# A change to a kernel

A Trainium2 kernel in raw Bass for eight cores. Each change is traced through the code before it is run; then its result is given, and at the end why.

## The inputs

From the reference program:

~~~python
D_MODEL = 1024
BATCH = 1
SEQ = 1024
DEPTH = 1
CHUNK = 64
Q_BLOCK = 128
MEM_LEN = 256
POOL_WIDTH = D_MODEL
POOL_WINDOWS = (2, 4, 8, 16)
POOL_GROUPS = len(POOL_WINDOWS)
POOL_GROUP_DIM = POOL_WIDTH // POOL_GROUPS
DIFF_HEADS = 8
DIFF_HEAD_DIM = 64
DIFF_WIDTH = DIFF_HEADS * 2 * DIFF_HEAD_DIM
LAMBDA_INIT_BASE = 0.8
LAMBDA_INIT_AMP = 0.6
LAMBDA_INIT_RATE = 0.3
REL_BUCKETS = 32
REL_MAX_DIST = 128
CROSS_HEADS = 4
CROSS_HEAD_DIM = D_MODEL // CROSS_HEADS
D_FF = 4 * D_MODEL
IN_WIDTH = POOL_WIDTH + 3 * DIFF_WIDTH
EPS = 1e-6
NEG_INF = -1e30
kernel_name = "hybrid_pool_diffattn_gated_encoder"
_drawn_inputs = setup_inputs
def setup_inputs(seed: int = 0) -> dict:
    key = jax.random.key(seed)
    ks = jax.random.split(key, 32)
    f32 = jnp.float32
    def nrm(k, shape, fan_in):
        return jax.random.normal(k, shape, f32) * (fan_in ** -0.5)
    def gain(k, shape):
        return 1.0 + 0.05 * jax.random.normal(k, shape, f32)
    L = DEPTH
    return {
        "x": jax.random.normal(ks[0], (BATCH, SEQ, D_MODEL), f32),
        "mem": jax.random.normal(ks[1], (BATCH, MEM_LEN, D_MODEL), f32),
        "norm_mix_g": gain(ks[2], (L, D_MODEL)),
        "w_in": nrm(ks[3], (L, D_MODEL, IN_WIDTH), D_MODEL),
        "w_pool_group": nrm(ks[4], (L, POOL_GROUPS, POOL_GROUP_DIM, POOL_GROUP_DIM), POOL_GROUP_DIM),
        "pool_scale": gain(ks[5], (L, POOL_WIDTH)),
        "w_a_proj": nrm(ks[6], (L, POOL_WIDTH, D_MODEL), POOL_WIDTH),
        "lambda_q1": 0.1 * jax.random.normal(ks[7], (L, DIFF_HEAD_DIM), f32),
        "lambda_k1": 0.1 * jax.random.normal(ks[8], (L, DIFF_HEAD_DIM), f32),
        "lambda_q2": 0.1 * jax.random.normal(ks[9], (L, DIFF_HEAD_DIM), f32),
        "lambda_k2": 0.1 * jax.random.normal(ks[10], (L, DIFF_HEAD_DIM), f32),
        "subln_g": gain(ks[11], (L, 2 * DIFF_HEAD_DIM)),
        "rel_bias": 0.1 * jax.random.normal(ks[12], (REL_BUCKETS, DIFF_HEADS), f32),
        "w_b_proj": nrm(ks[13], (L, DIFF_WIDTH, D_MODEL), DIFF_WIDTH),
        "w_gate": nrm(ks[14], (L, D_MODEL, 2 * D_MODEL), D_MODEL),
        "b_gate": 0.01 * jax.random.normal(ks[15], (L, 2 * D_MODEL), f32),
        "w_out": nrm(ks[16], (L, D_MODEL, D_MODEL), D_MODEL),
        "norm_cross_g": gain(ks[17], (L, D_MODEL)),
        "norm_mem_g": gain(ks[18], (L, D_MODEL)),
        "w_cq": nrm(ks[19], (L, D_MODEL, D_MODEL), D_MODEL),
        "w_ckv": nrm(ks[20], (L, D_MODEL, 2 * D_MODEL), D_MODEL),
        "w_co": nrm(ks[21], (L, D_MODEL, D_MODEL), D_MODEL),
        "norm_mlp_g": gain(ks[22], (L, D_MODEL)),
        "w_ff1": nrm(ks[23], (L, D_MODEL, D_FF), D_MODEL),
        "w_ff2": nrm(ks[24], (L, D_FF, D_MODEL), D_FF),
        "final_norm_g": gain(ks[25], (D_MODEL,)),
    }
def setup_inputs(seed=0):
    import zlib
    import numpy as np
    out = dict(_drawn_inputs(seed))
    spreads = {}
    factors = {'lambda_k1': 200.0,
     'lambda_q2': 8.0,
     'lambda_k2': 8.0,
     'subln_g': 2.698,
     'b_gate': 8.0,
     'norm_cross_g': 8.0,
     'norm_mem_g': 8.0,
     'lambda_q1': 64.0,
     'norm_mlp_g': 6.488}
    for name, (base, spread) in spreads.items():
        noise = np.random.default_rng([zlib.crc32(name.encode()), seed]).standard_normal(out[name].shape)
        drawn = base * np.exp(spread * noise) if base else spread * noise
        out[name] = __import__('jax').numpy.asarray(drawn.astype(out[name].dtype))
    for name, factor in factors.items():
        out[name] = (out[name] * factor).astype(out[name].dtype)
    return out
~~~

## The kernel

This version passes the check below. Parts that the changes do not touch are left out, as marked.

~~~python
from contextlib import ExitStack
import numpy as np
import concourse.bass as bass
import concourse.mybir as mybir
F32 = mybir.dt.float32
F32R = mybir.dt.float32r
ALU = mybir.AluOpType
ACT = mybir.ActivationFunctionType
AX = mybir.AxisListType
CORES = 8
P = 128
S = 1024
# ... lines 13 to 16 left out
HEADS = 8
# ... lines 18 to 22 left out
GROUPS = 4
# ... lines 24 to 31 left out
SPLIT_AHEAD = {"u cols": 4, "mixed": 4, "h cross": 4, "co": 3, "h mlp": 3, "cv": 6, "cross scores": 4, "cross probs": 4,
               "up": 3, "down": 4}
# ... lines 34 to 37 left out
C_X, C_OWN, C_MEM, C_H1, C_H2, C_H3, C_SUB = 0, 8, 10, 12, 14, 16, 18
NSTAT = C_SUB + HEADS
UNITS = []
FIRST = {}
UNIT = {}
PLAN = []
DONE = {}
NEEDS = []
LAST_READ = {}
RAW = []
SPLIT = []
# ... lines 49 to 53 left out
def _units(job, matrix, row, col, row_tiles, count):
    FIRST[job] = len(UNITS)
    for j in range(count):
        UNIT[job, j] = len(UNITS)
        UNITS.append((matrix, row + j * row_tiles * P, col, row_tiles))
def _pair(name, matrix):
    FIRST[(name, 0)] = len(UNITS)
    for i, j in PAIR:
        UNIT[(name, i), j] = len(UNITS)
        UNITS.append((matrix, 2 * j * P, i * HALF, 2))
def _place(what, bank=None, high=False):
    if bank is None:
# ... lines 66 to 69 left out
    _highs[bank] += high
def _step(*step, units=()):
    PLAN.append(step)
    DONE[step] = len(PLAN)
    for u in units:
        LAST_READ[u] = len(PLAN)
    NEEDS.append(max([NEEDS[-1] if NEEDS else 0] + [u + 1 for u in units]))
def _transposes(*what, bank=None, high=True):
    if bank is None:
        bank = 6 + _turn[1] % 2
        _turn[1] += 1
    _place(what, bank, high)
    _step(*what)
def _schedule():
# ... lines 84 to 102 left out
    def ck_units(c):
        _units(("ck", c), "w_ckv", 0, c * CDH, 4, 2)
    ck_units(0)
    ck_units(1)
    for g in range(GROUPS):
# ... lines 108 to 116 left out
    _pair("cq", "w_cq")
    for i in range(2):
        wide(("cv", i), "w_ckv", 0, D + i * HALF)
    _pair("co", "w_co")
    _pair("up", "w_ff1")
    for i in range(2, D_FF // HALF):
        wide(("up", i), "w_ff1", 0, i * HALF)
    for i in range(2):
        wide(("down", i), "w_ff2", 0, i * HALF, D_FF // (2 * P))
    def ck_steps(c, lo=0, hi=2, banks=(None, None)):
        if lo == 0:
            for d in range(2):
                _place(("ck", c, d), banks[d], high=True)
        for j in range(lo, hi):
            _step("ck", c, j, units=[FIRST[("ck", c)] + j])
# ... lines 132 to 134 left out
    def k_part(h, half, part):
        if part == 0:
            _place(("k", h, half), half, high=True)
        _step("k", h, half, part, units=[FIRST[("k", h)]])
    def v_job(pair, j):
        _place(("v", pair, j), 2 + j % 2 if pair == 0 else j % 2, high=True)
        _step("v", pair, j, units=[FIRST[("v", pair)], FIRST[("v", pair)] + 1])
    def gate_steps(part):
        if part % 2 == 0:
            _place(("gate", part // 2), 2)
        for j in range(2):
            _step("gate", part, j, units=[FIRST[("gate", part, j)]])
# ... lines 147 to 173 left out
    for i in range(4):
        _transposes("mem", i, bank=(6, 7, 2, 6)[i], high=False)
# ... lines 176 to 179 left out
    for h in range(HEADS):
        last = h == HEADS - 1
        _place(("scores", h, 0), 4)
        _step("scores", h, 0)
# ... lines 184 to 187 left out
        _place(("scores", h, 1), 4)
        _step("scores", h, 1)
# ... lines 190 to 200 left out
        _place(("attend", h), 1 if last else 3)
        _step("attend", h)
# ... lines 203 to 212 left out
    def u_steps(i):
        _place(("u", i))
        for g in (2 * i, 2 * i + 1):
            for j in range(2):
                _step("u", g, j, units=[FIRST[("u", g)] + j])
    def two(name, after={}, banks=(None, None)):
        for i in range(2):
            _place((name, i), banks[i])
        for n, (i, j) in enumerate(PAIR):
            linear(name, i, lo=j, hi=j + 1)
            if n in after:
                after[n]()
# ... lines 225 to 233 left out
    for i in range(2):
        _place(("mix", i))
        _step("mix", i, units=[FIRST[("mix", i)]])
# ... lines 237 to 248 left out
    for i in range(2):
        _transposes("h cross", i)
    ck_steps(3, lo=1)
    two("cq")
    _transposes("cq cols", 0)
    def cv_part(i, lo, hi):
        if lo == 0:
            for t in range(2):
                _place(("cv", i, t), high=True)
        linear("cv", i, lo=lo, hi=hi)
    cv_part(0, 0, 1)
    _transposes("cq cols", 1)
    cv_part(0, 1, 4)
    for i in range(2):
        _place(("cross scores", i), 4 + i)
        _step("cross scores", i)
    cv_part(1, 0, 1)
    for i in range(2):
        _transposes("cross probs", i)
    cv_part(1, 1, 2)
    for i in range(2):
        _place(("cross out", i))
    _step("cross out", 0)
    cv_part(1, 2, 3)
    _transposes("cross cols", 0)
    cv_part(1, 3, 4)
    two("co", {1: lambda: _step("cross out", 1), 2: lambda: _transposes("cross cols", 1),
               6: lambda: _transposes("h mlp", 0)}, (4, 5))
    two("up", {1: lambda: _transposes("h mlp", 1)})
    _transposes("ff", 0)
    for i in range(2, D_FF // HALF):
        _place(("up", i))
        linear("up", i)
        _transposes("ff", i - 1)
    for i in range(2):
        _place(("down", i))
        linear("down", i, lo=0, hi=4)
        if i == 0:
            _transposes("ff", D_FF // HALF - 1)
        linear("down", i, lo=4, hi=16)
_schedule()
def _slots(pools):
    used = {}
    result = []
    for u in range(len(UNITS)):
        slots = [(used.get(slot, -1), slot, step) for count0, count, first, last, step in pools
                 if first <= u < last for slot in range(count0, count0 + count)]
        before, slot, step = min(slots, key=lambda s: s[:2])
        result.append((slot, before, DONE[step] if step else 0))
# ... lines 298 to 303 stand in the diff
    (5, 2, FIRST["ck", 1] + 1, END, ("gate", HEADS - 1, 1)),
    (7, 1, FIRST["b", 1], END, ("heads", 1)),
    (8, 2, FIRST["ck", 3], END, ("merged", 1)),
    (10, 4, FIRST["b", 0], FIRST["cv", 0] + 4, ("attend", HEADS - 1)),
    (14, 4, FIRST["up", 0] + 2, END, ("cv", 1, 3)),
]
SPLIT_POOLS = [
    (0, 4, 0, END, None),
    (4, 4, FIRST["b", 0] + 2, FIRST["up", 0] + 8, ("u", GROUPS - 1, 1)),
    (8, 2, FIRST["up", 0], END, ("cross scores", 1)),
    (10, 2, FIRST["up", 0], END, ("cross out", 1)),
]
RAW_SLOTS = sum(p[1] for p in RAW_POOLS)
RAW = [(slot, ("unit", before) if before >= 0 else ("step", step) if step else None)
       for slot, before, step in _slots(RAW_POOLS)]
LOADS = [sum(RAW[v][0] == RAW[u][0] for v in range(u + 1)) for u in range(len(UNITS))]
SPLIT = [(slot, LAST_READ[before] if before >= 0 else step) for slot, before, step in _slots(SPLIT_POOLS)]
def build(nc, t, out):
    ctx = ExitStack()
    with ctx:
        origin = (nc.sbuf_base + 63) // 64 * 64
        def at(name, shape, offset, dt=F32):
# ... lines 326 to 328 left out
            assert origin + offset + n <= nc.sbuf_top, name
# ... lines 330 to 334 left out
        PM = at("scores", [P, 2, S], 88 * KB)
# ... lines 336 to 354 left out
        PL = at("pooled", [P, GROUPS, KT, P], 0)
        PLL = at("pooled_lo", [P, GROUPS, KT, P], 0, F32R)
        PLH = at("pooled_hi", [P, GROUPS, KT, P], 16 * KB, F32R)
# ... lines 358 to 378 left out
        def keep(name, shape, dt=F32):
            nonlocal o
# ... lines 381 to 393 left out
        WR = [keep(f"w_raw_{i}", [P, KT * P]) for i in range(4)]
        WH = [keep(f"w_hi_{i}", [P, KT * P], F32R) for i in range(4)]
        WL = [keep(f"w_lo_{i}", [P, KT * P], F32R) for i in range(4)]
        for start, count in ((0, 4), (48 * KB, 2), (64 * KB, 2)):
            for i in range(count):
                WH.append(at(f"w_hi_{len(WH)}", [P, KT * P], start + i * slot_bytes, F32R))
# ... lines 400 to 422 left out
        ROWS = keep("rows", [P, 4 * DH + GROUPS * HALO])
# ... lines 424 to 426 left out
        for start, count in ((offset_of["own_t"], 1), (offset_of["own_t_hi"], 2), (offset_of["attn_out"], 1),
                             (offset_of["gates"], 2), (64 * KB, 4), (32 * KB, 4)):
            for i in range(count):
                WR.append(at(f"w_raw_{len(WR)}", [P, KT * P], start + i * slot_bytes))
        TABLE = at("bias_table", [32, BL + HEADS], shared)
        OH, TBL = TABLE[:, 0:BL], TABLE[:, BL:]
        BR = at("bias_rows", [HEADS, BL], shared + 4 * (BL + HEADS))
        assert 4 * (BL + HEADS) + 4 * BL <= 12 * KB
        MTS = at("mem_t_staged", [P, KT, MEM], shared)
        PB = at("pooled_staged", [P, 2, KT // 2 * P], shared + 8 * KB)
        row_scratch = nc.dram_tensor("row_scratch", (HEADS, BL), F32, kind="Internal").ap()
        pooled_scratch = nc.dram_tensor("pooled_scratch", (P, GROUPS * KT * P), F32, kind="Internal").ap()
        mem_scratch = nc.dram_tensor("mem_scratch", (P, KT * MEM), F32, kind="Internal").ap()
        banks = [ctx.enter_context(nc.psum_tensor(f"bank{b}", [P, HALF], F32)) for b in range(4)]
        SC = ctx.enter_context(nc.psum_tensor("score_banks", [P, 2 * HALF], F32))
        TP = ctx.enter_context(nc.psum_tensor("transpose_banks", [P, 2 * HALF], F32))
        PS = [b[:, :] for b in banks] + [SC[:, 0:HALF], SC[:, HALF:], TP[:, 0:HALF], TP[:, HALF:]]
        def sem(name):
            return ctx.enter_context(nc.semaphore(name))
        tensor_done = sem("tensor_done")
        bank_hi = [sem(f"bank_hi_{b}") for b in range(8)]
# ... lines 448 to 453 stand in the diff
        x_loaded = [sem(f"x_loaded_{i}") for i in range(KT)]
        x_hi = sem("x_hi")
        x_lo = sem("x_lo")
        x_squared = sem("x_squared")
        x_summed = sem("x_summed")
        x_root = sem("x_root")
        x_rstd = sem("x_rstd")
        x_diagonals = sem("x_diagonals")
        k_scaled = sem("k_scaled")
        columns_loaded = sem("columns_loaded")
        table_loaded = sem("table_loaded")
        rows_loaded = sem("rows_loaded")
        mask_loaded = sem("mask_loaded")
        mask_set = sem("mask_set")
        bias_stored = sem("bias_stored")
        bias_loaded = sem("bias_loaded")
        bias_ready = sem("bias_ready")
        gate_bias_loaded = sem("gate_bias_loaded")
        mem_loaded = sem("mem_loaded")
# ... lines 473 to 499 left out
        pooled_lo = [sem(f"pooled_lo_{g}") for g in range(GROUPS)]
# ... lines 501 to 507 left out
        NORMS = ["own", "mem", "subln", "h1", "h2", "h3"]
        NORM = {n: i + 1 for i, n in enumerate(NORMS)}
        SQUARES = ["own", "halo", ("mem", 0), ("mem", 1)] + [("head", h) for h in range(HEADS)]
        SQUARES += [(n, i) for n in ("h1", "h2", "h3") for i in range(2)]
        SQUARED = {n: i + 1 for i, n in enumerate(SQUARES)}
        SCALED = {n: i + 1 for i, n in enumerate([(n, i) for n in ("mixed", "h cross", "h mlp") for i in range(2)])}
        def in_sbuf(*what):
            bank, n, _ = BANK[what]
            return bank_free[bank], n + 1
# ... lines 517 to 521 left out
        def split_before_bias(h):
            return NEEDS[DONE["scores", h, 1] - 1] + 3
        block = ctx.enter_context(nc.Block())
        def unit_view(slot, u):
            return slot[:].rearrange("p (k n) -> p k n", k=UNITS[u][3])
        def mem_low(engine, waits, i):
            ks = slice(4 * i, 4 * i + 4)
            waits.wait_ge(mem_hi, i + 1)
            engine.tensor_tensor(MNL[:, ks, :], MT[:, ks, :], MNH[:, ks, :].bitcast(F32),
                                 ALU.subtract).then_inc(mem_lo[i], 1)
        def pooled_low(engine, waits, g):
            waits.wait_ge(pooled_hi, g + 1)
            engine.tensor_tensor(PLL[:, g], PL[:, g], PLH[:, g].bitcast(F32), ALU.subtract).then_inc(pooled_lo[g], 1)
        @block.sync
        def _(sp):
            def load_units(lo, hi):
                for u in range(lo, hi):
                    matrix, row, col, row_tiles = UNITS[u]
                    w = t[matrix]
                    src = w[row:row + row_tiles * P, col:col + KT * P // row_tiles]
                    slot, after = RAW[u]
                    if after:
                        kind, n = after
# ... lines 545 to 548 left out
                    sp.dma_start(unit_view(WR[slot], u),
                                 src.rearrange("(k p) n -> p k n", p=P)).then_inc(w_loaded[slot], 16)
# ... lines 551 to 564 left out
            for i in range(3):
                sp.wait_ge(*in_sbuf("bias rows", i))
            sp.dma_start(row_scratch, BR[:]).then_inc(bias_stored, 16)
            sp.wait_ge(tensor_done, DONE["own", 2])
            sp.dma_start(MASK[:], t["front_mask"].partition_broadcast(P)).then_inc(mask_loaded, 16)
            sp.wait_ge(bias_stored, 16)
            def load_bias(h):
                if h:
                    sp.wait_ge(*in_sbuf("scores", h - 1, 1))
                src = row_scratch[h:h + 1, 0:1]
                sp.dma_start(BT[:], bass.AP(src.tensor, src.offset, [[1, P], [1, S]])).then_inc(bias_loaded, 16)
            def store_pooled(n):
                half, g = divmod(n, GROUPS)
# ... lines 578 to 591 left out
            load_units(11, split_before_bias(0))
# ... lines 593 to 595 left out
            for i in range(4):
                sp.wait_ge(*in_sbuf("mem", i))
# ... lines 598 to 600 left out
            for h in range(1, HEADS):
                if h > 1:
                    load_bias(h)
                loaded = split_before_bias(h - 1)
                if h == HEADS - 1:
                    load_units(loaded, loaded + 2)
                    loaded += 2
                    sp.wait_ge(tensor_done, DONE["k", h, 0, 1])
# ... lines 609 to 611 left out
                    for i in range(2):
                        sp.wait_ge(pooled_stored[i], 16 * GROUPS)
                    sp.dma_start(PL[:].rearrange("p g k c -> p (g k c)"), pooled_scratch).then_inc(pooled_loaded, 16)
                load_units(loaded, split_before_bias(h))
            sp.wait_ge(k_scaled, 2 * HEADS)
            sp.dma_start(H[:], t["x_own"][0:P, :]).then_inc(residual_loaded, 16)
            load_units(split_before_bias(HEADS - 1), FIRST["out", 0])
            sp.wait_ge(tensor_done, DONE["attend", HEADS - 1])
            sp.dma_start(FG[:], t["final_norm_g"].partition_broadcast(P)).then_inc(final_gain_loaded, 16)
            load_units(FIRST["out", 0], len(UNITS))
# ... lines 622 to 627 left out
        def _(pool):
            def high_parts(lo, hi):
                for u in range(lo, hi):
                    pool.wait_ge(w_loaded[RAW[u][0]], 16 * LOADS[u])
                    slot, after = SPLIT[u]
                    if after:
                        pool.wait_ge(tensor_done, after)
                    nc.gpsimd.tensor_scalar(WH[slot][:], WR[RAW[u][0]][:], 1.0, 1.0, ALU.mult,
                                            ALU.mult).then_inc(w_hi, 1)
# ... lines 637 to 639 left out
            def windows(lo, hi):
                for n in range(lo, hi):
                    half, g = divmod(n, GROUPS)
# ... lines 643 to 658 left out
                        pool.wait_ge(x_summed, done)
                    nc.gpsimd.tensor_tensor(sums, XTSQ[0][:, 0, :] if k == 1 else sums,
                                            XTSQ[k // 4][:, k % 4, :], ALU.add).then_inc(x_summed, 1)
            high_parts(0, 3)
            sum_squares(0, 1, KT)
            high_parts(3, 4)
            sum_squares(1, 1, KT)
            pool.wait_ge(mask_loaded, 16)
            pool.wait_ge(w_hi, 4)
            pool.wait_ge(x_summed, 2 * (KT - 1))
            nc.gpsimd.memset(MASK[P // 2:P, S - DH:S], NEG * DH ** 0.5).then_inc(mask_set, 1)
            pool.wait_ge(mask_set, 1)
            mask_bias(0)
            pool.wait_ge(own_t, 3)
            windows(0, 2)
            high_parts(4, 5)
            windows(2, 6)
            high_parts(5, 11)
            windows(6, 2 * GROUPS)
# ... lines 678 to 690 stand in the diff
            def fill(what):
                bank, n, _ = BANK[what]
                if n:
                    pe.wait_ge(bank_free[bank], n)
                return PS[bank]
            def wait_taken(*what):
                pe.wait_ge(*in_sbuf(*what))
            def product(acc, ah, al, bh, bl, start, stop):
                mm(acc, ah, bh, start=start, stop=False)
                mm(acc, ah, bl, start=False, stop=False)
                return mm(acc, al, bh, start=False, stop=stop)
            def unit(u):
                pe.wait_ge(w_lo, u + 1)
                slot = SPLIT[u][0]
                return unit_view(WH[slot], u), unit_view(WL[slot], u)
            def linear(job, j, u, ah, al, k0=None, last=3):
                acc = fill(job) if j == 0 else PS[BANK[job][0]]
                wh, wl = unit(u)
                for i in range(2):
# ... lines 710 to 723 left out
            def k_part(h, half, part):
                acc = fill(("k", h, half)) if part == 0 else PS[half]
                u = FIRST["k", h]
# ... lines 727 to 732 left out
            def v_job(pair, j):
                acc = fill(("v", pair, j))
                u = FIRST["v", pair]
# ... lines 736 to 744 left out
            def scores(h, m):
                fill(("scores", h, m))
# ... lines 747 to 757 left out
            def attend(h):
                acc = fill(("attend", h))
# ... lines 760 to 769 left out
            def ck_job(c, lo=0, hi=2):
                accs = [fill(("ck", c, d)) if lo == 0 else PS[BANK["ck", c, d][0]] for d in range(2)]
                for j in range(lo, hi):
                    wh, wl = unit(FIRST["ck", c] + j)
# ... lines 774 to 780 left out
            def cv_units(i, lo, hi):
                accs = [fill(("cv", i, m)) if lo == 0 else PS[BANK["cv", i, m][0]] for m in range(2)]
                for j in range(lo, hi):
                    wh, wl = unit(FIRST["cv", i] + j)
# ... lines 785 to 791 left out
            def gate(part):
                for j in range(2):
                    acc = fill(("gate", part // 2)) if part % 2 + j == 0 else PS[BANK["gate", part // 2][0]]
                    wh, wl = unit(FIRST["gate", part, j])
# ... lines 796 to 804 left out
            def two(name, a, ready, after={}):
                for n, (i, j) in enumerate(PAIR):
                    half(name, i, a, ready, lo=j, hi=j + 1)
                    if n in after:
                        after[n]()
# ... lines 810 to 857 left out
            for h in range(HEADS - 1):
                scores(h, 0)
                k_part(h + 1, 0, 0)
                scores(h, 1)
# ... lines 862 to 866 left out
                attend(h)
# ... lines 868 to 874 left out
            scores(h, 0)
            gate(h)
            scores(h, 1)
# ... lines 878 to 883 left out
            attend(h)
            ck_job(1, lo=1)
            def u_job(i):
                acc = fill(("u", i))
                for gl in range(2):
                    g = 2 * i + gl
                    pe.wait_ge(pooled_lo[g], 1)
                    for j in range(2):
                        wh, wl = unit(FIRST["u", g] + j)
# ... lines 893 to 900 left out
            def mix(i):
                wait_taken("u cols", i)
                acc = fill(("mix", i))
                wh, wl = unit(FIRST["mix", i])
# ... lines 905 to 936 left out
            def h_transposes(name, source, i):
                wait_taken(source, i)
                columns((name, i), H[:], i)
            ck_job(3, hi=1)
            for i in range(2):
                h_transposes("h cross", "out", i)
            ck_job(3, lo=1)
            two("cq", A1, "h cross")
            def cq_transposes(i):
                wait_taken("cq", i)
                columns(("cq cols", i), NAT[0][:], i)
            def cross_scores(i):
                acc = fill(("cross scores", i))
                wait_taken("cq cols", i)
                for cl in range(2):
                    c = 2 * i + cl
                    for d in range(2):
                        wait_taken("ck", c, d)
# ... lines 955 to 958 left out
            def cross_out(i):
                acc = fill(("cross out", i))
                wait_taken("cross probs", i)
# ... lines 962 to 977 left out
            for i in range(2):
                wait_taken("cross scores", i)
                transposes(("cross probs", i), [CP[:, c, m * P:(m + 1) * P] for c in (2 * i, 2 * i + 1)
# ... lines 981 to 984 left out
            def cross_transposes(i):
                wait_taken("cross out", i)
                columns(("cross cols", i), NAT[1][:], i)
            cross_transposes(0)
            cv_units(1, 3, 4)
            two("co", A1, "cross cols", {1: lambda: cross_out(1), 2: lambda: cross_transposes(1),
                                         6: lambda: h_transposes("h mlp", "co", 0)})
            def ff_transposes(i):
                pe.wait_ge(ff_squared, i + 1)
                transposes(("ff", i), [FN[:, i % 2, c * P:(c + 1) * P] for c in range(4)])
            two("up", A0, "h mlp", {1: lambda: h_transposes("h mlp", "co", 1)})
            ff_transposes(0)
            for i in range(2, D_FF // HALF):
                half("up", i, A0)
                ff_transposes(i - 1)
            for i in range(2):
                for j in range(16):
                    if i == 0 and j == 4:
                        ff_transposes(D_FF // HALF - 1)
                    if i == 0 and j % 2 == 0:
                        wait_taken("ff", j // 2)
                    linear(("down", i), j, FIRST["down", i] + j, FTH, FTL, last=15)
# ... lines 1007 to 1013 stand in the diff
            def square(what, src, out, column, scale=1.0):
                if SQUARED[what] > 1:
                    act.wait_ge(squared, SQUARED[what] - 1)
                A(out, src, ACT.Square, scale=scale, accum_out=column).then_inc(squared, 1)
            def root(name, c0, n):
                act.wait_ge(var_ready, NORM[name])
                A(SQR[:, c0:c0 + n], VAR[:, c0:c0 + n], ACT.Sqrt).then_inc(root_ready, 1)
            def x_high(half, k):
                act.wait_ge(x_loaded[4 * half + k // 2], 16)
                A(XTH[:, half, k, :], XT[half][:, k, :], ACT.Copy,
                  scale=CC[:, V_MIX + k:V_MIX + k + 1]).then_inc(x_hi, 1)
            def x_square(half, k):
                if half:
                    act.wait_ge(x_summed, max(k, 1))
                A(XTSQ[k // 4][:, k % 4, :], XT[half][:, k, :], ACT.Square).then_inc(x_squared, 1)
            def x_roots(half):
                act.wait_ge(*in_sbuf("x squares", half))
                c = slice(C_X + 4 * half, C_X + 4 * half + 4)
                A(SQR[:, c], VAR[:, c], ACT.Sqrt).then_inc(x_root, 1)
            def rstd_row(half):
                finished("x rows", half)
                A(XRSTD[:, half * HALF:(half + 1) * HALF], PS[BANK["x rows", half][0]],
                  ACT.Copy).then_inc(bank_free[BANK["x rows", half][0]], 1)
            def take(dst, *job, step, scale=1.0):
                finished(*step)
                A(dst, PS[BANK[job][0]], ACT.Copy, scale=scale).then_inc(bank_free[BANK[job][0]], 1)
            def k_high(h, half):
                act.wait_ge(k_scaled, 2 * h + half + 1)
                r = slice(half * HALF, (half + 1) * HALF)
                A(KS[0:DH, 0, r], PS[half][0:DH, :], ACT.Copy)
                signal_high(A(KS[DH:P, 1, r], PS[half][DH:P, :], ACT.Copy), "k", h, half)
            def v_high(pair, lo=0, hi=4):
                for j in range(lo, hi):
                    finished("v", pair, j)
                    act.wait_ge(x_rstd, 1 + j // 2)
                    for i in range(2):
                        n = 2 * j + i
                        ins = A(VS[:, 2 * n:2 * n + 2, 0:P], tiles(PS[BANK["v", pair, j][0]])[:, 2 * i:2 * i + 2, :],
                                ACT.Copy, scale=RS[:, C_X + n:C_X + n + 1])
                    signal_high(ins, "v", pair, j)
            def exp(h, m):
                act.wait_ge(*in_sbuf("scores", h, m))
                A(PM[:, m, :], PM[:, m, :], ACT.Exp, scale=-1.0, bias=NM[:, h % 2, m:m + 1],
                  accum_out=LS[:, h, m:m + 1]).then_inc(exp_done, 1)
            def columns_high(dst, *what, scale=1.0):
                finished(*what)
                signal_high(A(dst, PS[BANK[what][0]].rearrange("p (k c) -> p k c", c=P), ACT.Copy, scale=scale), *what)
            def head_square(h):
                act.wait_ge(*in_sbuf("attend", h))
# ... lines 1063 to 1065 left out
            A(SQR[:, C_OWN:C_OWN + 2], SS[:, C_OWN:C_OWN + 2], ACT.Sqrt).then_inc(root_ready, 1)
# ... lines 1067 to 1084 left out
            for r in range(3):
                ks = slice(3 * r, min(3 * r + 3, KT))
                act.wait_ge(own_t, r + 1)
                signal_high(A(XOH[:, ks, :], XR[:, ks, 0:P], ACT.Copy), "own", r)
# ... lines 1089 to 1103 left out
            for i in range(2):
                A(MN[:, i, :], MN[:, i, :], ACT.Copy,
# ... lines 1106 to 1109 left out
            for i in range(4):
                finished("mem", i)
                bank = BANK["mem", i][0]
                for n in range(2):
                    k = 2 * i + n
                    ins = A(MTS[:, k, :], PS[bank][:, n * MEM:(n + 1) * MEM], ACT.Copy,
                            scale=CC[:, V_MEM + k:V_MEM + k + 1])
                ins.then_inc(bank_free[bank], 1)
            take(QN[:, 0:HALF], "q", 0, step=("q", 0, 3))
            def q_high(i):
# ... lines 1120 to 1122 left out
                A(QD[0:DH, hs, 0, :], bank[0:DH], ACT.Copy)
                A(QD[DH:P, hs, 0, :], bank[0:DH], ACT.Copy)
                A(QD[0:DH, hs, 1, :], bank[DH:P], ACT.Copy)
                signal_high(A(QD[DH:P, hs, 1, :], bank[DH:P], ACT.Copy), "q heads", i)
            q_high(0)
            take(QN[:, HALF:], "q", 1, step=("q", 1, 3))
            act.wait_ge(lam_dot, 2)
            A(LAM[:, 2:4], LAM[:, 0:2], ACT.Exp).then_inc(lam_exp, 1)
            for h in range(HEADS - 1):
                for m in range(2):
                    exp(h, m)
                k_high(h + 1, 0)
                if h == 0:
                    act.wait_ge(pooled, 2 * GROUPS)
                for i in range(2):
                    columns_high(ATH[:, 4 * i:4 * i + 4, :], "probs", h, i)
                k_high(h + 1, 1)
                head_square(h)
                if h == 1:
                    q_high(1)
                if h in (1, 3, 5):
                    v_high((h + 1) // 2)
            act.wait_ge(mem_t_loaded, 16)
            for i in range(2):
                A(MNH[:, 4 * i:4 * i + 4, :], MT[:, 4 * i:4 * i + 4, :], ACT.Copy).then_inc(mem_hi, 1)
# ... lines 1148 to 1155 stand in the diff
                    signal_high(A(CKH[:, 2 * c + d, :], PS[BANK["ck", c, d][0]][:, 0:MEM], ACT.Copy), "ck", c, d)
            ck_high(0)
            for i in range(2):
                columns_high(ATH[:, 4 * i:4 * i + 4, :], "probs", h, i)
# ... lines 1160 to 1168 stand in the diff
            take(NAT[0][:, 0:HALF], "u", 0, step=("u", 1, 1))
            for i in range(2):
                columns_high(PTH[:, 4 * i:4 * i + 4, :], "heads", i, scale=GSUB[:, 0:1])
            for j in range(4):
                act.wait_ge(*in_sbuf("gate", j))
            A(GATE[:], GATE[:], ACT.Sigmoid).then_inc(gate_done, 1)
            take(NAT[0][:, HALF:], "u", 1, step=("u", 3, 1))
            for i in range(2):
                columns_high(AH[0][:, 4 * i:4 * i + 4, :], "u cols", i)
# ... lines 1178 to 1183 stand in the diff
                              ACT.Copy), *what)
            for i in range(2):
                scaled_high(1, "mixed", i)
            columns_high(AH[0][:, 0:4, :], "merged", 0)
# ... lines 1188 to 1201 stand in the diff
            columns_high(AH[0][:, 0:4, :], "cq cols", 0)
            def cv_high(i):
                finished("cv", i, 3)
                for m in range(2):
                    signal_high(A(CVH[:, m, i * HALF:(i + 1) * HALF], PS[BANK["cv", i, m][0]], ACT.Copy), "cv", i, m)
# ... lines 1207 to 1212 stand in the diff
                    c = 2 * i + cl
                    ins = A(CP[:, c, :], PS[bank][:, cl * MEM:(cl + 1) * MEM], ACT.Exp, scale=CDH ** -0.5,
                            bias=CNM[:, c:c + 1], accum_out=CLS[:, c:c + 1])
                ins.then_inc(bank_free[bank], 1)
            for i in range(2):
                columns_high(PTH[:, 4 * i:4 * i + 4, :], "cross probs", i)
            for i in range(2):
                if i:
                    cv_high(1)
                finished("cross out", i)
                act.wait_ge(cross_recip, i + 1)
                bank = BANK["cross out", i][0]
                for cl in range(2):
                    c = 2 * i + cl
                    ins = A(NAT[1][:, c * CDH:(c + 1) * CDH], PS[bank][:, cl * CDH:(cl + 1) * CDH], ACT.Copy,
                            scale=CRL[:, c:c + 1])
# ... lines 1229 to 1239 stand in the diff
                bank = BANK["up", i][0]
                A(FN[:, i % 2, :], PS[bank], ACT.Relu, scale=RS[:, C_H2:C_H2 + 1]).then_inc(bank_free[bank], 1)
                act.wait_ge(*in_sbuf("up", i))
                A(FN[:, i % 2, :], FN[:, i % 2, :], ACT.Square).then_inc(ff_squared, 1)
                if i:
# ... lines 1245 to 1251 stand in the diff
            V = nc.vector
            split = 0
            edges = 0
            def follows(ins):
                nonlocal edges
                edges += 1
                ins.then_inc(edge, 1)
                dve.wait_ge(edge, edges)
            def split_for(*step, ahead=None):
                nonlocal split
                needed = NEEDS[DONE[step] - 1]
                if ahead is None:
                    ahead = SPLIT_AHEAD.get(step[0], 2)
                while split < min(len(UNITS), needed + ahead):
# ... lines 1266 to 1272 stand in the diff
                assert split >= needed + min(ahead, 0), step
            def finished(*step):
                split_for(*step)
                dve.wait_ge(tensor_done, DONE[step])
            def bank_of(*what):
                return PS[BANK[what][0]]
            def signal_free(ins, *what):
                ins.then_inc(bank_free[BANK[what][0]], 1)
            def rstd(name, last, c0, n, count, halves=False):
                dve.wait_ge(squared, SQUARED[last])
                if halves:
                    follows(V.tensor_tensor(SS[:, c0:c0 + 1], SS[:, c0:c0 + 1], SS[:, c0 + 1:c0 + 2], ALU.add))
                c = slice(c0, c0 + n)
                V.tensor_scalar(VAR[:, c], SS[:, c], 1.0 / count, EPS, ALU.mult, ALU.add).then_inc(var_ready, 1)
                dve.wait_ge(root_ready, NORM[name] + 1)
                V.reciprocal(RS[:, c], SQR[:, c]).then_inc(rstd_ready, 1)
                dve.wait_ge(rstd_ready, NORM[name])
            def columns_low(hi, lo, *what, scale=None):
                split_for(*what)
                dve.wait_ge(*high_taken(*what))
                if scale is None:
# ... lines 1294 to 1307 left out
            def x_norm(half):
                c = slice(C_X + 4 * half, C_X + 4 * half + 4)
                dve.wait_ge(tensor_done, DONE["x squares", half])
# ... lines 1311 to 1318 left out
            def k_scale(h, half, ahead=None):
                split_for("k", h, half, 1, ahead=ahead)
                dve.wait_ge(*in_sbuf("x rows", half))
                dve.wait_ge(tensor_done, DONE["k", h, half, 1])
# ... lines 1323 to 1338 left out
            def pool_group(n):
                half, g = divmod(n, GROUPS)
# ... lines 1341 to 1356 left out
            def k_low(h, half, ahead=None):
                split_for("k", h, half, 1, ahead=ahead)
# ... lines 1359 to 1363 left out
            def v_low(pair, lo=0, hi=4):
                for j in range(lo, hi):
                    split_for("v", pair, j, ahead=None if pair else 0)
# ... lines 1367 to 1376 left out
            def bias_scores(h, m):
                split_for("scores", h, m, ahead=0)
                dve.wait_ge(tensor_done, DONE["scores", h, m])
                dve.wait_ge(bias_ready, h + 1)
                signal_free(V.tensor_tensor_reduce(out=PM[:, m, :], in0=SC[:, :], in1=BT[:], scale=-(DH ** -0.5),
                                                   scalar=3e38, op0=ALU.add, op1=ALU.min,
                                                   accum_out=NM[:, h % 2, m:m + 1]), "scores", h, m)
                split_for("scores", h, m)
# ... lines 1385 to 1394 left out
            def head_out(h):
                finished("attend", h)
                signal_free(V.tensor_reduce(O[:, h, :], bank_of("attend", h)[:, 0:2 * P].rearrange(
                    "p (l e) -> p e l", l=2), AX.X, ALU.add), "attend", h)
# ... lines 1399 to 1404 left out
            split_for("k", 0, 0, 0, ahead=0)
            x_low(0, 0, KT)
            split_for("v", 0, 0, ahead=0)
            for i in range(3):
                dve.wait_ge(tensor_done, DONE["bias rows", i])
# ... lines 1410 to 1430 left out
            k_scale(0, 0, ahead=0)
            x_norm(1)
            k_low(0, 0, ahead=0)
            pool_group(0)
            pool_group(1)
            split_for("q", 0, 1, ahead=0)
            rstd("mem", ("mem", 1), C_MEM, 2, D)
            pool_group(2)
            k_scale(0, 1, ahead=0)
            pool_group(3)
            v_low(0, 2, 3)
            k_low(0, 1, ahead=0)
            split_for("q", 0, 2, ahead=1)
            pool_group(4)
            pool_group(5)
            split_for("q", 0, 3, ahead=2)
            v_low(0, 3, 4)
            def q_low(i):
                split_for("q heads", i, ahead=3 - i)
# ... lines 1450 to 1461 left out
            split_for("scores", 0, 0, ahead=0)
# ... lines 1463 to 1466 left out
            for h in range(HEADS - 1):
# ... lines 1468 to 1477 left out
                if h % 2 or h == HEADS - 2:
                    split_for("gate", h, 1, ahead=1)
                k_scale(h + 1, 1)
                if h % 2 and h < HEADS - 2:
                    split_for("v", (h + 1) // 2, 0, ahead=-1)
                k_low(h + 1, 1)
                if h == 0:
                    for i in range(2):
                        dve.wait_ge(pooled_stored[i], 16 * GROUPS)
                head_out(h)
                if h % 2:
                    gate_in(h // 2)
                if h in (0, 2, 4):
                    split_for("scores", h + 1, 0, ahead=1)
                if h == 1:
                    q_low(1)
                if h % 2:
                    v_low((h + 1) // 2)
                if h == HEADS - 2:
# ... lines 1497 to 1502 stand in the diff
                    dve.wait_ge(*high_taken("ck", c, d))
                    signal_free(V.tensor_tensor(CKL[:, 2 * c + d, :], bank_of("ck", c, d)[:, 0:MEM],
                                                CKH[:, 2 * c + d, :].bitcast(F32), ALU.subtract), "ck", c, d)
            bias_scores(h, 0)
            split_for("ck", 0, 1, ahead=0)
            bias_scores(h, 1)
            gate_in(h // 2)
            combine(h)
            ck_low(0)
            probs_low(h)
# ... lines 1513 to 1519 stand in the diff
            ck_low(1)
            for i in range(2):
                ks = slice(4 * i, 4 * i + 4)
                columns_low(PTH[:, ks, :], PTL[:, ks, :], "heads", i, scale=GSUB[:, 0:1])
            for i in range(2):
                ks = slice(4 * i, 4 * i + 4)
                columns_low(AH[0][:, ks, :], AL[0][:, ks, :], "u cols", i)
            def scaled_columns(gain, *what):
                i = what[1]
                finished(*what)
                scaled = tiles(T32[:, i, :])
                V.tensor_tensor(scaled, tiles(bank_of(*what)),
                                CC[:, gain + 4 * i:gain + 4 * i + 4].unsqueeze(2).broadcast_to([P, 4, P]),
                                ALU.mult).then_inc(scaled_t, 1)
            def scaled_low(a, *what):
                i = what[1]
                ks = slice(4 * i, 4 * i + 4)
                dve.wait_ge(*high_taken(*what))
# ... lines 1538 to 1545 left out
            def gated_a(i):
# ... lines 1547 to 1549 left out
                dve.wait_ge(*in_sbuf("a", i))
# ... lines 1551 to 1569 left out
            for i in range(2):
                scaled_columns(V_CROSS, "h cross", i)
            for i in range(2):
                scaled_low(1, "h cross", i)
            ck_low(3)
            rstd("h1", ("h1", 1), C_H1, 1, D, halves=True)
            columns_low(AH[0][:, 0:4, :], AL[0][:, 0:4, :], "cq cols", 0)
# ... lines 1577 to 1583 left out
            columns_low(AH[0][:, 4:8, :], AL[0][:, 4:8, :], "cq cols", 1)
            cv_low(0)
            for i in range(2):
                cs = slice(2 * i, 2 * i + 2)
                finished("cross scores", i)
                follows(V.reduce_max(CMX[:, cs], bank_of("cross scores", i).rearrange("p (c m) -> p c m", c=2), AX.X))
                V.tensor_scalar(CNM[:, cs], CMX[:, cs], -(CDH ** -0.5), None, ALU.mult).then_inc(cross_neg, 1)
            for i in range(2):
                cs = slice(2 * i, 2 * i + 2)
                dve.wait_ge(*in_sbuf("cross scores", i))
                V.reciprocal(CRL[:, cs], CLS[:, cs]).then_inc(cross_recip, 1)
            for i in range(2):
                ks = slice(4 * i, 4 * i + 4)
                columns_low(PTH[:, ks, :], PTL[:, ks, :], "cross probs", i)
            split_for("cv", 1, 3)
            for i in range(2):
                if i:
                    cv_low(1)
                    split_for("co", 0, 1, ahead=5)
                ks = slice(4 * i, 4 * i + 4)
                columns_low(AH[1][:, ks, :], AL[1][:, ks, :], "cross cols", i)
            for i in range(2):
                add_to_h("co", i, 3)
                scaled_columns(V_MLP, "h mlp", i)
                scaled_low(0, "h mlp", i)
            split_for("up", 1, 1)
            rstd("h2", ("h2", 1), C_H2, 1, D, halves=True)
# ... lines 1611 to 1613 left out
            split_for("up", 1, 3)
            for i in range(2, D_FF // HALF):
                split_for("up", i, 1)
                ff_low(i - 2)
                split_for("up", i, 3)
            ff_low(D_FF // HALF - 2)
            ff_low(D_FF // HALF - 1)
            for i in range(2):
                for j in range(0, 15, 2):
                    split_for("down", i, j)
                add_to_h("down", i, 15)
            rstd("h3", ("h3", 1), C_H3, 1, D, halves=True)
            dve.wait_ge(final_gain_loaded, 16)
            for i in range(2):
                c = slice(i * HALF, (i + 1) * HALF)
                V.scalar_tensor_tensor(out=NAT[1][:, c], in0=H[:, c], scalar=RS[:, C_H3:C_H3 + 1], in1=FG[:, c],
# ... lines 1630 to 1640 left out
def kernel(**inputs):
# ... lines 1642 to 1651 left out
    for c in range(CORES):
# ... lines 1653 to 1655 left out
        fix = [(2 << g) / min(first - i + 1, 2 << g) for g in range(GROUPS) for i in range(HALO)]
# ... lines 1657 to 1671 left out
~~~

## The check

Each version is built for the chip and then run in the instruction-level simulator with its race detector on. The run must end, and the outputs must be finite and agree with the reference within bounds. A version can fail by a data race, a semaphore race, a deadlock, NaN or inf, wrong values, a read of memory that it has not written, or a refusal by the build. The simulator fills memory that was never written with NaN and refuses most reads of bytes that still belong to an earlier tile.

## Change 1, to the kernel above

~~~diff
--- before.py
+++ after.py
@@ -298,6 +298,8 @@
         used[slot] = u
     return result
 END = len(UNITS)
+HIGH_ACT = FIRST["ck", 1]
+HIGH_AHEAD = 2
 RAW_POOLS = [
     (0, 4, 0, END, None),
     (4, 1, FIRST["v", 1], END, ("scores", 1, 0)),
@@ -448,6 +450,7 @@
         bank_free = [sem(f"bank_free_{b}") for b in range(8)]
         w_loaded = [sem(f"w_loaded_{i}") for i in range(RAW_SLOTS)]
         w_hi = sem("w_hi")
+        w_hi_act = sem("w_hi_act")
         w_lo = sem("w_lo")
         own_loaded = sem("own_loaded")
         residual_loaded = sem("residual_loaded")
@@ -678,13 +681,7 @@
             high_parts(11, split_before_bias(0))
             for h in range(1, HEADS):
                 mask_bias(h)
-                high_parts(split_before_bias(h - 1), split_before_bias(h) if h < HEADS - 1 else FIRST["ck", 1])
-            mem_low(nc.gpsimd, pool, 1)
-            high_parts(FIRST["ck", 1], FIRST["u", 1])
-            pooled_low(nc.gpsimd, pool, 2)
-            high_parts(FIRST["u", 1], FIRST["u", 2])
-            pooled_low(nc.gpsimd, pool, 3)
-            high_parts(FIRST["u", 2], len(UNITS))
+                high_parts(split_before_bias(h - 1), split_before_bias(h) if h < HEADS - 1 else HIGH_ACT)
         @block.tensor
         def _(pe):
             mm = nc.tensor.matmul
@@ -1007,7 +1004,25 @@
         @block.scalar
         def _(act):
             A = nc.scalar.activation
+            high = HIGH_ACT
+            def high_for(*step, ahead=None):
+                nonlocal high
+                needed = NEEDS[DONE[step] - 1]
+                if ahead is None:
+                    ahead = SPLIT_AHEAD.get(step[0], 2) + HIGH_AHEAD
+                while high < min(len(UNITS), needed + ahead):
+                    slot, after = SPLIT[high]
+                    if after > DONE[step]:
+                        break
+                    act.wait_ge(w_loaded[RAW[high][0]], 16 * LOADS[high])
+                    if after:
+                        act.wait_ge(tensor_done, after)
+                    A(WH[slot][:], WR[RAW[high][0]][:], ACT.Copy).then_inc(w_hi_act, 1)
+                    high += 1
+                assert high >= min(needed, len(UNITS)), step
             def finished(*step):
+                if DONE[step] >= DONE["scores", HEADS - 1, 0]:
+                    high_for(*step)
                 act.wait_ge(tensor_done, DONE[step])
             def signal_high(ins, *what):
                 ins.then_inc(bank_hi[BANK[what][0]], 1)
@@ -1148,8 +1163,9 @@
             def pooled_high(g):
                 A(PLH[:, g], PL[:, g], ACT.Copy).then_inc(pooled_hi, 1)
             h = HEADS - 1
-            exp(h, 0)
-            exp(h, 1)
+            for m in range(2):
+                high_for("scores", h, m)
+                exp(h, m)
             def ck_high(c):
                 finished("ck", c, 1)
                 for d in range(2):
@@ -1160,9 +1176,12 @@
             act.wait_ge(pooled_loaded, 16)
             for g in range(GROUPS):
                 pooled_high(g)
+                if g < 2:
+                    high_for("attend", h, ahead=2 + 2 * g)
             head_square(h)
             root("subln", C_SUB, HEADS)
             ck_high(1)
+            high_for("u", 1, 1)
             act.wait_ge(head_factors, 1)
             for h in range(HEADS):
                 A(O[:, h, :], O[:, h, :], ACT.Copy, scale=SCL[:, h:h + 1]).then_inc(heads_scaled, 1)
@@ -1178,6 +1197,7 @@
             for i in range(2):
                 take(NAT[1][:, i * HALF:(i + 1) * HALF], "mix", i, step=("mix", i))
             def scaled_high(a, *what):
+                high_for(*what)
                 act.wait_ge(scaled_t, SCALED[what])
                 i = what[1]
                 signal_high(A(AH[a][:, 4 * i:4 * i + 4, :], T32[:, i, :].rearrange("p (k c) -> p k c", c=P),
@@ -1188,14 +1208,16 @@
             ck_high(2)
             columns_high(AH[0][:, 4:8, :], "merged", 1)
             def h_square(name, source, column, i):
-                act.wait_ge(*in_sbuf(source, i))
+                high_for(*source, i, 15 if source[0] == "down" else 3)
+                act.wait_ge(*in_sbuf(*source, i))
                 square((name, i), H[:, i * HALF:(i + 1) * HALF], SQ[:], SS[:, column + i:column + i + 1])
             for i in range(2):
-                h_square("h1", "out", C_H1, i)
+                h_square("h1", ("out",), C_H1, i)
             for i in range(2):
                 scaled_high(1, "h cross", i)
             ck_high(3)
             root("h1", C_H1, 1)
+            high_for("cq", 0, 1)
             act.wait_ge(rstd_ready, NORM["h1"])
             for i in range(2):
                 take(NAT[0][:, i * HALF:(i + 1) * HALF], "cq", i, step=("cq", i, 3), scale=RS[:, C_H1:C_H1 + 1])
@@ -1207,6 +1229,7 @@
             columns_high(AH[0][:, 4:8, :], "cq cols", 1)
             cv_high(0)
             for i in range(2):
+                high_for("cross scores", i)
                 act.wait_ge(cross_neg, i + 1)
                 bank = BANK["cross scores", i][0]
                 for cl in range(2):
@@ -1229,11 +1252,12 @@
                 ins.then_inc(bank_free[bank], 1)
                 columns_high(AH[1][:, 4 * i:4 * i + 4, :], "cross cols", i)
             for i in range(2):
-                h_square("h2", "co", C_H2, i)
+                h_square("h2", ("co",), C_H2, i)
                 scaled_high(0, "h mlp", i)
             root("h2", C_H2, 1)
             def ff_high(i):
                 columns_high(FTH[:, 4 * i:4 * i + 4, :], "ff", i)
+            high_for("up", 0, 3)
             act.wait_ge(rstd_ready, NORM["h2"])
             for i in range(D_FF // HALF):
                 finished("up", i, 3)
@@ -1245,7 +1269,7 @@
                     ff_high(i - 1)
             ff_high(D_FF // HALF - 1)
             for i in range(2):
-                h_square("h3", "down", C_H3, i)
+                h_square("h3", ("down",), C_H3, i)
             root("h3", C_H3, 1)
         @block.vector
         def _(dve):
@@ -1266,7 +1290,10 @@
                     slot, after = SPLIT[split]
                     if after > DONE[step]:
                         break
-                    dve.wait_ge(w_hi, split + 1)
+                    if split < HIGH_ACT:
+                        dve.wait_ge(w_hi, split + 1)
+                    else:
+                        dve.wait_ge(w_hi_act, split + 1 - HIGH_ACT)
                     V.tensor_tensor(WL[slot][:], WR[RAW[split][0]][:], WH[slot][:].bitcast(F32),
                                     ALU.subtract).then_inc(w_lo, 1)
                     split += 1
@@ -1497,6 +1524,7 @@
                     split_for("gate", h + 1, 1, ahead=0)
                     mem_low(V, dve, 0)
             h = HEADS - 1
+            mem_low(V, dve, 1)
             def ck_low(c):
                 split_for("ck", c, 1)
                 for d in range(2):
@@ -1513,7 +1541,8 @@
             pooled_low(V, dve, 0)
             split_for("ck", 1, 1)
             head_out(h)
-            pooled_low(V, dve, 1)
+            for g in range(1, GROUPS):
+                pooled_low(V, dve, g)
             split_for("u", 1, 1, ahead=0)
             rstd("subln", ("head", h), C_SUB, HEADS, P)
             V.tensor_tensor(SCL[:], RS[:, C_SUB:C_SUB + HEADS], RL[:, :, 0], ALU.mult).then_inc(head_factors, 1)
~~~

### Trace

1. Hunks in order.
- Constants: `HIGH_ACT = FIRST["ck", 1]` and `HIGH_AHEAD = 2`.
- New semaphore `w_hi_act`.
- Pool queue: `high_parts` stops at `HIGH_ACT`; `mem_low(…, 1)`, `pooled_low` 2 and 3 and the later `high_parts` go.
- ACT queue: `high_for` writes `WH[slot]` from `WR` and increments `w_hi_act`. It is called from `finished` (from step `("scores", 7, 0)` on), from `scaled_high` and `h_square`, and at named places around `exp`, `pooled_high`, `ck_high(1)`, "cq", "cross scores" and "up".
- `h_square` takes tuples.
- DVE: `split_for` waits on `w_hi_act` from unit `HIGH_ACT`; `mem_low` 1 and `pooled_low` 1 to 3 now run there.

2. Is the new operand legal? `A(WH[slot][:], WR[...][:], ACT.Copy)` moves 1024 fp32 elements per partition from SBUF to an F32R SBUF tile, as `XOH` is already written. The Trainium skill's page on ScalarE gives it SBUF operands and a plain copy. No space grows: no tensor is added, only one semaphore. Closed.

3. Semaphore counts. Pool's last call ends at `HIGH_ACT`, so `w_hi` reaches `HIGH_ACT`; DVE asks at most `split + 1` with `split < HIGH_ACT`. From there DVE asks `split + 1 - HIGH_ACT`, starting at 1, and ACT increments once per unit in order. Each semaphore has one incrementing queue. Closed.

4. Can ACT overwrite a `WH` slot that is still read? `act.wait_ge(tensor_done, after)` uses the last tensor read of the old unit. PE reads it only after `pe.wait_ge(w_lo, u + 1)`, and `w_lo` follows the DVE read of `WH`. Both readers are therefore ordered before the write.

5. Moved low parts. `mem_low(V, dve, 1)` waits for `mem_hi` at 2; ACT issues both copies before `exp(7, 0)`, with no DVE wait printed between them. `pooled_low` 1 to 3 wait for `pooled_hi` 2 to 4, and ACT issues all four before `head_square(h)`. Between them stand `high_for("attend", h, ahead=2)` and `ahead=4`, which wait for no tensor step later than attend 7. DVE has `probs_low(h)` ahead of its first `pooled_low`, so attend can run. Closed.

6. ACT is now an in-order queue that both converts weights and serves the norms. Does DVE ever wait for a conversion that stands behind an ACT wait on DVE? Near the end of head 7 the ACT order, contiguous in the diff, is:
- `pooled_high(g)` for g 0 to 3, with `high_for("attend", h, ...)` at g 0 and 1
- `head_square(h)`
- `root("subln", C_SUB, HEADS)`
- `ck_high(1)`
- `high_for("u", 1, 1)`

The DVE order is:
- `pooled_low(V, dve, 0)`
- `split_for("ck", 1, 1)`
- `head_out(h)`
- `pooled_low` for g 1 to 3
- `split_for("u", 1, 1, ahead=0)`
- `rstd("subln", ...)`

7. Unit numbers. Let C = `FIRST["ck", 1]`. `ck_units` makes two units: C, C+1. The loop over g follows `ck_units(1)`, and `u_steps` uses two units per group. Lines 108 to 116 are left out; with nothing else between, u0 is C+2, C+3 and u1 is C+4, C+5. Extra units would only push u1 later. `split_for("u", 1, 1, ahead=0)` must reach `needed` = `FIRST["u", 1] + 2` = C+6, so DVE waits for `w_hi_act` at 6, the high part of C+5.

8. How far has ACT gone before `root`?
- At `("scores", 7, 1)` the ahead is 4; the exact `needed` rests on left-out lines, but nothing past what attend needs can have been used.
- `ck_high(0)` calls `finished("ck", 0, 1)`: needed C, ahead 4, so at most C to C+3.
- At attend, PE shows `ck_job(1, lo=1)` after `attend(h)`, so only the first ck 1 unit is needed by then: needed C+1. With `ahead=4` the loop runs while high < C+5, so C+4 is the last unit. C+5 is not converted.

9. Could the slot rule still let C+5 through elsewhere? `SPLIT_POOLS` gives slots 0 to 3 to these units; slots 4 to 7 start at `FIRST["b", 0] + 2` and need step `("u", 3, 1)`, so they cannot serve u1. Four slots rotate, so C+5 takes the slot of C+1, the second ck 1 unit. Its `LAST_READ` is `DONE["ck", 1, 1]`, later than `DONE["attend", 7]`. Under any attend or earlier step, `if after > DONE[step]: break` would stop ACT anyway. The first ACT call whose step is late enough is `finished("ck", 1, 1)` inside `ck_high(1)`, behind `root`.

10. Can `root` pass without that conversion? It does `act.wait_ge(var_ready, NORM[name])`. `NORMS` puts "subln" third, so the value is 3. The printed increment is in `rstd`, after the VAR write, once per norm; own and mem supply two. The third is issued by `rstd("subln", ...)`, which on DVE stands behind `split_for("u", 1, 1, ahead=0)`. The Trainium skill's page on PSUM calls the ScalarE and VectorE queues strict FIFO, so neither can step past its wait.

11. Does another queue free it? Pool no longer converts units from C, and only ACT increments `w_hi_act`. PE can finish ck 1 1, which lifts the slot condition, but ACT is then held at `root` and does not reach `high_for`. The old Pool conversions stood on a third queue without this wait. The cycle is ACT `root` → DVE `rstd` → DVE split of C+5 → ACT `ck_high(1)` → ACT `root`.

12. Later places, briefly. `high_for("cq", 0, 1)` and `high_for("up", 0, 3)` stand after their `root` calls, but before them `scaled_high` and `ck_high(3)` convert ahead. Raw slots opened by tensor steps such as `("merged", 1)` could also hold ACT, but the deciding plan lines are left out. These lie behind the cycle.

13. The cycle in steps 6 to 11 depends on no timing: both waits are always issued, and the slot rule keeps the u1 second unit out of reach before ck 1 1. No earlier race was found. The forecast is a deadlock in head 7 between ACT and DVE.

Verdict before the run: it deadlocks (chance of passing: 6 in 100).

### Result

The version deadlocked.

~~~text
DeadlockException: Deadlock detected!
simulate(): machine quiescent with 42 timeline(s) still parked — deadlock:
  core 0 I-2855: parked on SemWait { wait: SyncWait { sync_type: semaphore, id: 137, ant_name: Some("w_lo"), wait_mode: sem_ge_imm, wait_value: Some(48), wait_reg: None }, receive_overhead_ns: 29 }
  core 0 I-354: parked on SemWait { wait: SyncWait { sync_type: semaphore, id: 100, ant_name: Some("tensor_done"), wait_mode: sem_ge_imm, wait_value: Some(138), wait_reg: None }, receive_overhead_ns: 0 }
  core 0 I-4519: parked on SemWait { wait: SyncWait { sync_type: semaphore, id: 175, ant_name: Some("var_ready"), wait_mode: sem_ge_imm, wait_value: Some(3), wait_reg: None }, receive_overhead_ns: 8 }
  core 0 I-5638: parked on SemWait { wait: SyncWait { sync_type: semaphore, id: 136, ant_nam
~~~

## Trying a fix

Steps 6 to 11 found this: `var_ready` 3 is ACT's `root("subln", ...)`, `w_lo` 48 PE's `unit(47)`, likely C+5. `tensor_done` 138 has no named queue; the text is cut. ACT must convert DVE's units before `root`; "h2" has the same order with `split_for("up", 1, 1)`.

~~~diff
--- before.py
+++ after.py
@@ -1180,4 +1180,5 @@
                     high_for("attend", h, ahead=2 + 2 * g)
             head_square(h)
+            high_for("u", 1, 1, ahead=0)
             root("subln", C_SUB, HEADS)
             ck_high(1)
@@ -1255,4 +1256,5 @@
                 h_square("h2", ("co",), C_H2, i)
                 scaled_high(0, "h mlp", i)
+            high_for("up", 1, 1, ahead=3)
             root("h2", C_H2, 1)
             def ff_high(i):
~~~

With `ahead=0` ACT converts exactly what DVE's split needs before `rstd`. The slot wait is for ck 1 1, which PE can finish without that norm. The line before "h2" equals DVE's own reach and emits nothing if those units are already converted. Counts stay one increment per unit and no space is added. The risk is a later cycle that the first one hid, around "merged" or "out", where plan lines are left out. Chance of passing: 77 in 100.

The patched version passed the check.

The run confirms that no cycle remains in the simulator with both calls in place; the patched version was not run on a chip. The patch cures the fault. It gives up only letting `root("subln", ...)` start before the conversion of C+5. The call before "h2" was not tested alone, so its need is not proven. That `w_lo` 48 belongs to C+5 was a guess at left-out lines, marked "likely".

## Why change 1 failed

A queue may not put a wait on its partner ahead of work that the partner must receive before it answers. The rule is in the code's waits plus the PSUM page's strict FIFO for ScalarE and VectorE. In the original kernel Pool made these high parts, on a queue without the `var_ready` wait. A chip would hang as well (not run).

The trace in hindsight. The forecast was right, and steps 8 to 10 decided it. Step 7's C+6 fits the message: with `w_lo` 48, C would be 42 and C+5 is unit 47. Steps 1 and 5 list `pooled_low` 1 with the moved parts, but `pooled_low(V, dve, 1)` already stood on the DVE queue before the change; only `mem_low` 1 and `pooled_low` 2 and 3 came from Pool.

Steps 7 and 8 rested partly on left-out lines, the units between ck 1 and u and the tensor order before attend; the parked waits agree with both. Step 12's doubt about later places is settled for the simulator only: the patched version ran to the end, with a second added call before `root("h2", C_H2, 1)`. Whether "up" would have blocked without that call, its run does not show.

To carry over. When a conversion moves onto an in-order queue that also serves a handshake, compare the last unit converted before each handshake wait with the unit its partner must take before answering, including the slot rule that can stop the conversion early.
